# A change to a kernel

A Trainium2 kernel in Tile. Each change is traced through the code before it is run; then its result is given, and at the end why.

## The inputs

From the reference program:

~~~python
D_MODEL = 1024
BATCH = 1
SEQ = 256
DEPTH = 1
CHUNK = 64
Q_BLOCK = 128
SB_HEADS = 8
SB_HEAD_DIM = 64
SB_WIDTH = SB_HEADS * SB_HEAD_DIM
RW_HEADS = 8
RW_HEAD_DIM = 64
RW_WIDTH = RW_HEADS * RW_HEAD_DIM
W_LORA = 64
A_LORA = 64
G_LORA = 128
GN_EPS = RW_HEAD_DIM * 1e-5
N_BRANCH = 2
SB_COLS = 3 * SB_WIDTH
RW_COLS = 3 * RW_WIDTH + W_LORA + A_LORA + G_LORA
GATE_COLS = N_BRANCH * D_MODEL
IN_COLS = SB_COLS + RW_COLS + GATE_COLS
D_FF = ((8 * D_MODEL + 3 * 256 - 1) // (3 * 256)) * 256
RMS_EPS = 1e-6
MEM_LEN = 256
ATT_WIDTH = D_MODEL // 2
HEAD_DIM = 64
N_ATT_HEADS = ATT_WIDTH // HEAD_DIM
CONV_WIDTH = D_MODEL - ATT_WIDTH
CONV_K = 3
DILATED_PATTERNS = ((128, 1), (512, 4), (2048, 16))
N_MEM_HEADS = 4
MEM_HEAD_DIM = D_MODEL // N_MEM_HEADS
D_FF_2 = 4 * D_MODEL
NORM_EPS = 1e-6
NEG_INF = -1e30
IN_COLS_2 = 3 * ATT_WIDTH + 3 * CONV_WIDTH
_drawn_inputs = setup_inputs
def setup_inputs(seed=0):
    out = dict(first_inputs(seed))
    for name, value in second_inputs(seed + 1).items():
        if name != "x":
            out[name + "_2"] = value
    return out
def setup_inputs(seed=0):
    import zlib
    import numpy as np
    out = dict(_drawn_inputs(seed))
    spreads = {}
    factors = {'lnx_b': 4.558,
     'g_mix_2': 6.088,
     'g_attn_out_2': 8.0,
     'g_conv_out_2': 8.0,
     'g_xattn_2': 8.0,
     'g_mem_2': 8.0,
     'g_mlp_2': 7.439,
     'g_final_2': 2.725}
    for name, (base, spread) in spreads.items():
        noise = np.random.default_rng([zlib.crc32(name.encode()), seed]).standard_normal(out[name].shape)
        drawn = base * np.exp(spread * noise) if base else spread * noise
        out[name] = __import__('jax').numpy.asarray(drawn.astype(out[name].dtype))
    for name, factor in factors.items():
        out[name] = (out[name] * factor).astype(out[name].dtype)
    return out
~~~

## The kernel

This version passes the check below. Parts that the changes do not touch are left out, as marked.

~~~python
import math
from contextlib import ExitStack
import concourse.bass as bass
import concourse.tile as tile
from concourse import mybir
from concourse._compat import with_exitstack
F32 = mybir.dt.float32
F32R = mybir.dt.float32r
BF16 = mybir.dt.bfloat16
AF = mybir.ActivationFunctionType
ALU = mybir.AluOpType
AX = mybir.AxisListType
PSUM = bass.MemoryType.PSUM
DRAM = bass.MemoryType.DRAM
P = 128
T = 256
D = 1024
KC = D // P
KS = 4
FFN_FIRST = [("w_ffn_gate", 0), ("w_ffn_up", 0), ("w_ffn_gate", 1), ("w_ffn_up", 1)]
SW = KS * 256
AHEAD = 3
HD = 64
NH = 8
NP = NH // 2
CH = 64
FF = 2816
NEG = -1e30
EPS = 1e-6
PHASE = 192
GN_EPS = HD * 1e-5
VECS = [
# ... lines 33 to 37 left out
VOFF = {}
# ... lines 39 to 42 left out
NVEC = _o
CONSTS = [
# ... lines 45 to 48 left out
COFF = {}
# ... lines 50 to 53 left out
NCST = _o
NRES = COFF["eyeT"][0]
WEIGHTS = {
# ... lines 57 to 61 left out
}
def slabs(rows, cols, width=256):
    out, off, per = [], 0, SW // width
    for c in range(0, cols, width):
        for k in range(0, rows // P, per):
            m = min(per, rows // P - k)
            out.append((off, k, m, c))
            off += P * m * width
    return out
def width(name):
    return 256 if len(WEIGHTS[name]) < 3 else WEIGHTS[name][2]
def blocks(name):
    return -(-(WEIGHTS[name][0] // P) // (SW // width(name)))
class Net:
    def __init__(self, ctx, tc, io):
# ... lines 77 to 82 left out
        pool = lambda name, bufs=1, **k: ctx.enter_context(tc.tile_pool(name=name, bufs=bufs, **k))
        self.keep = pool("keep")
        self.cst = self.keep.tile([P, NRES], F32, name="cst")
        self.vec = self.keep.tile([P, NVEC], F32, name="vec")
        self.small = self.keep.tile([P, 8], F32, name="small")
        self.ones = self.keep.tile([P, P], F32, name="ones")
# ... lines 89 to 93 left out
        self.xh = acts.tile([P, KC, T], F32R, name="xh")
        self.xl = acts.tile([P, KC, T], F32R, name="xl")
        self.zh = acts.tile([P, NP, T], F32R, name="zh")
        self.zl = acts.tile([P, NP, T], F32R, name="zl")
    def shift(self, pool, bytes_):
        t = pool.tile([P, bytes_ // 4], F32, name="shift")
        self.nc.gpsimd.memset(t[:, 0:1], 0.0)
    def psum(self, ctx, **bufs):
        for k, b in bufs.items():
            p = ctx.enter_context(self.tc.tile_pool(name=f"{k}{b}", bufs=b, space=PSUM, reuse_waits="tile"))
            setattr(self, "p" + k, p)
    def c(self, name):
        o, n = COFF[name]
        return self.cst[:, o:o + n]
    def load_c(self, pool, name):
        o, w = COFF[name]
        t = pool.tile([P, w], F32, name=name)
        self.nc.scalar.dma_start(t, self.io["cst"][:, o:o + w])
        return t
    def v(self, name, i):
        o = VOFF[name] + i
        return self.vec[:, o:o + 1]
    def _chain(self, ins):
        if self.last_table is not None:
            self.tc.add_manual_dep(
                ins.ins, self.last_table.name,
                mybir.DependencyInfo(mybir.DependencyClass.NoSync, mybir.DependencyReason.DATA),
                reason="table order")
        self.last_table = ins.ins
    def table(self, name):
        self._chain(self.nc.scalar.preload_act_table_set(name))
    def act(self, out, in_, func, **k):
        self._chain(self.nc.scalar.activation(out, in_, func, **k))
    def weave(self, steps):
        self.side = iter(steps)
    def unweave(self):
        for _ in self.side:
            pass
        self.side = None
    def plan(self, *items):
        for name, groups in items:
            self.queue += [(name, g * blocks(name) + b) for g in groups for b in range(blocks(name))]
    def plan_together(self, *groups, then=()):
        for b in range(blocks(groups[0][0])):
            if b == 1:
                self.plan(*then)
            self.queue += [(name, g * blocks(name) + b) for name, g in groups]
    def fetch(self, ahead):
        while self.queue and len(self.ready) < ahead:
            name, i = self.queue.pop(0)
            self.ready.append((name, i, self.slab(name, i)))
    def slab(self, name, i):
# ... lines 146 to 148 left out
        raw = self.pr.tile([P, SW], F32, tag="wraw", name="wraw")
        hi = self.ph.tile([P, SW], F32R, tag="whi", name="whi")
        lo = self.pl.tile([P, SW], F32R, tag="wlo", name="wlo")
        nc.sync.dma_start(raw[:, :w], self.io[name][off:off + P * w].rearrange("(p n) -> p n", p=P))
        nc.scalar.copy(hi[:, :w], raw[:, :w])
        nc.vector.tensor_sub(lo[:, :w], raw[:, :w], hi[:, :w].bitcast(F32))
# ... lines 155 to 157 left out
    def group(self, name, g, xh, xl, tok=False, ps=None):
        ps = self.bank() if ps is None else ps
        for b in range(blocks(name)):
            self.block(ps, name, g, b, xh, xl, tok)
        return ps
    def together(self, groups, xh, xl, between=None):
        banks = [self.bank() for _ in groups]
        for b in range(blocks(groups[0][0])):
            if b == 1 and between is not None:
                between()
            for ps, (name, g) in zip(banks, groups):
                self.block(ps, name, g, b, xh, xl, False)
        return banks
    def tokens(self, name, g, xh, xl):
        banks = [self.bank().rearrange("p c t -> p (c t)") for _ in range(2)]
        per, count = blocks(name), WEIGHTS[name][0] // P
        for b in range(per):
            hi, lo, k0, m = self.next_slab(name, g * per + b)
            for t, ps in enumerate(banks):
                tt = slice(t * P, (t + 1) * P)
                for k in range(m):
                    kk = k0 + k
                    for i, (a, w) in enumerate(((xh, hi), (xh, lo), (xl, hi))):
                        self.mm(ps, a[:, kk, tt], w[:, k, :], start=kk == 0 and i == 0,
                                stop=kk == count - 1 and i == 2)
        return banks
    def next_slab(self, name, i):
        if self.side is not None:
            next(self.side, None)
        self.fetch(AHEAD)
        which, j, slab = self.ready.pop(0)
        assert (which, j) == (name, i), (which, j, name, i)
        return slab
    def bank(self):
        return self.pmm.tile([P, 2, T], F32, tag="mm", name="mm")
    def block(self, ps, name, g, b, xh, xl, tok):
# ... lines 194 to 198 left out
        for c in range(cols):
            cc = slice(c * P, (c + 1) * P)
            for k in range(m):
                for t, (w, a) in enumerate(((hi, xh), (hi, xl), (lo, xh))):
                    first = b == 0 and c == 0 and k == 0 and t == 0
                    last = b == per - 1 and c == cols - 1 and k == m - 1 and t == 2
                    if tok:
                        lhsT, rhs = a[:, k0 + k, cc], w[:, k, :]
                    else:
                        lhsT, rhs = w[:, k, cc], a[:, k0 + k, :]
                    self.nc.tensor.matmul(ps[:, c, :], lhsT, rhs, start=first, stop=last,
                                          skip_group_check=True)
    def ax(self, name):
        return self.pax.tile([P, 512], F32, tag="ax", name=name)
    def sx(self, name):
        return self.psx.tile([P, 512], F32, tag="sx", name=name)
    def zz(self, name):
        return self.pzz.tile([P, 2, 512], F32, tag="zz", name=name)
    def mm(self, out, lhsT, rhs, start=True, stop=True):
        self.nc.tensor.matmul(out, lhsT, rhs, start=start, stop=stop, skip_group_check=True)
    def split(self, src, hi, lo):
        self.nc.scalar.copy(hi, src)
        self.nc.vector.tensor_sub(lo, src, hi.bitcast(F32))
    def rstd(self, pool, src, width, tag, turned=False):
        return self.rstd_sum(pool, [self.squares(pool, src)], width, tag, turned=turned)
    def sumsq(self, pool, s, acc):
        sq = pool.tile([P, 2, T], F32, tag="t2", name="sq", bufs=self.t2)
        self.nc.scalar.activation(sq, s, AF.Square)
        if acc is None:
            return sq
        a2 = pool.tile([P, 2, T], F32, tag="t2", name="sqa", bufs=self.t2)
        self.nc.vector.tensor_add(a2, acc, sq)
        return a2
    def turns(self, ps):
        for i in range(4):
            self.nc.tensor.transpose(ps[:, T + i % 2 * P:T + (i % 2 + 1) * P], self.c("ident"), self.c("ident"))
    def rstd_sum(self, pool, parts, width, tag, square=None, turned=False):
        ps = self.ax("ssum")
        for i, p in enumerate(parts):
            self.mm(ps[:, :T], self.ones, p, start=i == 0)
        if turned:
            self.turns(ps)
        lg = pool.tile([P, T], F32, tag="t1", name="lg", bufs=1)
        r = pool.tile([P, T], F32, tag=tag, name=tag)
        self.act(lg, ps[:, :T], AF.Ln, bias=self.eps, scale=1.0 / width)
        self.act(r, lg, AF.Exp, scale=-0.5)
        if square is not None:
            self.act(square, lg, AF.Exp, scale=-1.0)
        return r
    def rstd_tok(self, pool, parts, width, square=None, out=None):
        pr = self.ax("rtok")
        for i, p in enumerate(parts):
            for t in range(2):
                self.mm(pr[:, t:t + 1], p[:, t * P:(t + 1) * P], self.ones[:, 0:1],
                        start=i == 0 and t == 0)
        rt = pool.tile([P, 2], F32, name="rt") if out is None else out
        self.act(rt, pr[:, 0:2], AF.Ln, bias=self.eps, scale=1.0 / width)
        if square is not None:
            self.act(square, rt, AF.Exp, scale=-1.0)
        self.act(rt, rt, AF.Exp, scale=-0.5)
        return rt
    def scaled(self, src, gname, hi, lo, first=0):
        for i, s in enumerate(src, first):
            for j in range(2):
                k, g = 2 * i + j, self.v(gname, 2 * i + j)
                self.nc.scalar.activation(hi[:, k, :], s[:, j, :], AF.Copy, scale=g)
                self.nc.vector.scalar_tensor_tensor(lo[:, k, :], s[:, j, :], g, hi[:, k, :].bitcast(F32),
                                                    op0=ALU.mult, op1=ALU.subtract)
    def squares(self, pool, src):
        acc = None
        for s in src:
            acc = self.sumsq(pool, s, acc)
        return self.folded(acc)
    def halves(self, pool, s):
        sq = self.sumsq(pool, s, None)
        return [sq[:, 0, :], sq[:, 1, :]]
    def folded(self, acc):
        self.nc.vector.tensor_add(acc[:, 0, :], acc[:, 0, :], acc[:, 1, :])
        return acc[:, 0, :]
    def normed(self, pool, src, r, gname, hi, lo):
        for i, s in enumerate(src):
            h = pool.tile([P, 2, T], F32, tag="t2", name="nh", bufs=self.t2)
            for j in range(2):
                self.nc.vector.scalar_tensor_tensor(
                    h[:, j, :], s[:, j, :], self.v(gname, 2 * i + j), r, op0=ALU.mult, op1=ALU.mult)
            self.split(h, hi[:, 2 * i:2 * i + 2, :], lo[:, 2 * i:2 * i + 2, :])
def staggered(count, *stages, apart=1):
    n = len(stages)
    for s in range(count + n - 1):
        for k, stage in zip(range(n - 1, -1, -1), stages):
            if 0 <= s - k < count:
                stage(s - k)
        for _ in range(apart):
            yield
def pair(t):
    return t.rearrange("p (o t) -> p o t", o=1).to_broadcast([P, 2, T])
def pairs(t):
    return [t[:, i:i + 2, :] for i in range(0, t.shape[1], 2)]
@with_exitstack
def network(ctx, tc, io, out):
    nc = tc.nc
# ... lines 300 to 323 left out
    n.plan(("w_up_2", range(4, 16)), ("w_down_2", range(2)))
    first(n)
    n.t2 = 5
    tmp = ctx.enter_context(tc.tile_pool(name="tmp", bufs=1, reuse_waits="tile"))
    n.psum(ctx, mm=4, ax=4)
    res = ctx.enter_context(tc.tile_pool(name="res", bufs=1, reuse_waits="tile"))
    n.x = res.tile([P, KC, T], F32, name="x")
    nc.scalar.dma_start(n.x.rearrange("p c t -> p (c t)"), io["x"])
    with ExitStack() as mid:
        mem = mid.enter_context(tc.tile_pool(name="mem", bufs=1, reuse_waits="tile"))
        kT = [mem.tile([P, KC, T], F32R, name=f"kT{i}") for i in range(2)]
        vm = [mem.tile([P, 2, D], F32R, name=f"vm{i}") for i in range(2)]
        with tc.tile_pool(name="wide", bufs=1, reuse_waits="tile") as wide:
# ... lines 337 to 346 left out
def first(n):
    nc, tc = n.nc, n.tc
    with ExitStack() as ctx:
        tmp = ctx.enter_context(tc.tile_pool(name="tmp1", bufs=1))
# ... lines 351 to 353 left out
        one = ctx.enter_context(tc.tile_pool(name="one", bufs=1))
        n.shift(one, 608)
        s4 = ctx.enter_context(tc.tile_pool(name="s4", bufs=14))
        dr = ctx.enter_context(tc.tile_pool(name="dr", bufs=1, space=DRAM))
        n.shift(ctx.enter_context(tc.tile_pool(name="gap", bufs=1)), 640)
        def S(name, *shape):
            return s4.tile([P, *(shape or (NP, T))], F32, tag="s4", name=name)
        def B(name, *shape):
            return b4.tile([P, *(shape or (NP, T))], F32, tag="b4", name=name)
        xin = [S("x0"), S("x1")]
        for i in range(2):
            nc.sync.dma_start(xin[i].rearrange("p c t -> p (c t)"), n.io["x"][:, i * 1024:(i + 1) * 1024])
            n.fetch(1)
        nc.scalar.dma_start(n.vec, n.io["vec"])
        n.table("natural_log_exp_and_others")
        xp = pairs(xin[0]) + pairs(xin[1])
        start = ExitStack()
        xg = start.enter_context(tc.tile_pool(name="xg", bufs=1))
        gh = xg.tile([P, KC, T], F32R, name="gh")
        gl = xg.tile([P, KC, T], F32R, name="gl")
# ... lines 374 to 381 left out
        omu = one.tile([P, 14], F32, name="omu")
        o = VOFF["mu_rw"]
        nc.vector.tensor_scalar(omu, n.vec[:, o:o + 14], -1.0, 1.0, op0=ALU.mult, op1=ALU.add)
        oka = one.tile([P, NP], F32, name="oka")
        o = VOFF["k_a"]
        nc.vector.tensor_scalar(oka, n.vec[:, o:o + NP], -1.0, 1.0, op0=ALU.mult, op1=ALU.add)
        pad = [one.tile([P, 2, 272], F32, tag="pad", name=f"pad{i}", bufs=2) for i in range(2)]
# ... lines 389 to 393 left out
        def shifted(g, dst, d0, scale=None, swapped=False):
# ... lines 395 to 400 left out
            y = tmp.tile([P, 2, T], F32, tag="c2", name="y", bufs=3) if swapped else out
# ... lines 402 to 416 left out
        shifted(0, xs, 0, r)
        nc.sync.dma_start(n.cst, n.io["cst"][:, :NRES])
        nc.sync.dma_start(lora, n.io["lora"])
        nc.sync.dma_start(gup, n.io["g_up"])
        nc.sync.dma_start(w0b, n.io["w0"].rearrange("(o f) -> o f", o=1).to_broadcast([P, 512]))
        kf = S("k")
        shifted(1, kf, 0, r)
# ... lines 424 to 426 left out
        b4 = ctx.enter_context(tc.tile_pool(name="b4", bufs=8))
# ... lines 428 to 430 left out
        for h in range(2):
            ps = n.ax("wraw")
            n.mm(ps, xs[0:64, 0, h * P:(h + 1) * P], lora[0:64, :])
            wr = tmp.tile([P, 512], F32, tag="c2", name="wr", bufs=3)
# ... lines 435 to 454 left out
        EP = s4.tile([P, 4 * NP, CH + 1], F32, tag="rv", name="EP", bufs=3)
        nc.vector.memset(EP[:, :, 0:1], 1.0)
        EN = S("EN")
# ... lines 458 to 472 left out
        pend = one.tile([P, NP, 4], F32, name="pend")
# ... lines 474 to 477 left out
        for i in range(2):
            ps = n.ax("kss")
            ksq = tmp.tile([P, 2, T], F32, tag="c2", name="ksq", bufs=3)
            nc.scalar.activation(ksq, kk[:, 2 * i:2 * i + 2, :], AF.Square)
            n.mm(ps, n.c("blk"), ksq)
            cl = tmp.tile([P, 2, T], F32, tag="c2", name="cl", bufs=3)
# ... lines 484 to 487 left out
        AR = [S(f"AR{h}", NP, 2, P) for h in range(2)]
# ... lines 489 to 501 left out
        KB = [S(f"KB{h}", NP, 2, 2, CH) for h in range(2)]
        RX = [S(f"R{h}", NP, 2, P) for h in range(2)]
        BK = [S(f"BK{h}", NP, 2, P) for h in range(2)]
# ... lines 505 to 520 left out
        rT, vT = (s4.tile([P, NP, T], F32, tag="rv", name=k, bufs=3) for k in "rv")
# ... lines 522 to 551 left out
        park = dr.tile([2, P, NP * T], F32, name="park")
        flat = lambda t: t.rearrange("p j c -> p (j c)")
        nc.sync.dma_start(park[0], flat(gT))
        nc.sync.dma_start(park[1], flat(gb))
        MG = [[S(f"MG{h}{q}", NP, 2, P) for q in range(2)] for h in range(2)]
        Y0 = S("Y0")
        scrM = dr.tile([2, NH, 4, 32, 32], F32, name="scrM")
        both = lambda c: n.c(c).rearrange("p (o x) -> p o x", o=1).to_broadcast([P, 2, 2 * P])
        for h in range(2):
            for q in range(2):
                pn = [n.ax("mgnh") for _ in range(2)]
                for i in range(2):
                    for c in range(2):
                        cc = slice(64 * c, 64 * c + 64)
                        for r_ in range(2):
                            rr = slice(64 * r_, 64 * r_ + 64)
                            o = pn[r_][:, i * T:(i + 1) * T].rearrange("p (a s) -> p a s", a=2)[:, :, cc]
                            n.mm(o, KB[h][rr, 2 * q + i, c].rearrange("p k s -> p (k s)"),
                                 AR[h][rr, 2 * q + i, :, cc], start=i == 0 and c == 0)
                nh = []
                for r_ in range(2):
# ... lines 573 to 575 left out
                    nh.append(tmp.tile([P, 2, 2, P], F32, tag="c2", name="nhm", bufs=3))
                    nc.vector.tensor_mul(nh[r_].rearrange("p i a s -> p i (a s)"), ps, both("kmask"))
                for b in range(4):
                    bb = slice(32 * b, 32 * b + 32)
                    nc.sync.dma_start(scrM[h, 4 * q:4 * q + 4, b].rearrange("u i t -> i u t"),
                                      MG[h][q][bb, :, 0, bb])
                psn = [n.sx("nv") for _ in range(2)]
                halves = [(i, r_, slice(64 * r_, 64 * r_ + 64)) for i in range(2) for r_ in range(2)]
                for i, r_, rr in halves:
                    n.mm(psn[i][:, rr], nh[r_][:, i, 0, :], Vt[:, h, 2 * q + i, rr], start=r_ == 0)
# ... lines 586 to 598 left out
        def sb_v(g):
            ps = n.group("w_sb", 4 + g, n.xh, n.xl, tok=True)
            nc.vector.tensor_copy(vs_[:, :, g * 256:(g + 1) * 256], ps)
        Q = s4.tile([P, 2, 528], F32, tag="rv", name="Q", bufs=3)
        qf = Q.rearrange("p g x -> p (g x)")
        for e in range(2):
            nc.sync.dma_start(qf[64 * e:64 * e + 64, :1024], scrM.rearrange("h u b i t -> (h u b) (i t)"))
        nc.vector.memset(qf[:, 0:1024:33], 1.0)
        diag = Q[:, :, :512].rearrange("p g (i t) -> p g i t", t=32)
        TF = one.tile([P, 2, 272], F32, tag="pad", name="TF", bufs=2)
        aux = one.tile([P, 2, 272], F32, tag="pad", name="aux", bufs=2)
        tf = TF.rearrange("p g x -> p (g x)")
        nc.gpsimd.memset(tf, 0.0)
        for e in range(2):
            for g in range(2):
                o = 272 * g + 8 * e
                nc.gpsimd.memset(tf[64 * e:64 * e + 64, o:o + 33 * 7 + 1:33], 1.0)
        tri = TF[:, :, :256].rearrange("p g (r t) -> p g r t", t=32)
        for t in range(1, 16):
            pr = tmp.tile([P, 2, 8, 16], F32, tag="c2", name="pr", bufs=3)
            q = diag[:, :, 0:t + 1, t:t + 1].rearrange("p g i o -> p g o i").to_broadcast([P, 2, 8, t + 1])
            nc.vector.tensor_mul(pr[:, :, :, :t + 1], tri[:, :, :, :t + 1], q)
            nc.vector.tensor_reduce(tri[:, :, :, t:t + 1], pr[:, :, :, :t + 1], axis=AX.X, op=ALU.add)
        scrX = dr.tile([64, 2, 128], F32, name="scrX")
        own, wq = (aux[:, g, :128].rearrange("p (r t) -> p r t", t=16) for g in range(2))
        nc.scalar.copy(own, tri[:, 1, :, :16])
        low16 = S("low16", 16, 16)
        for e in range(2):
            nc.sync.dma_start(scrX[:, e, :], own[64 * e:64 * e + 64].rearrange("p r t -> p (r t)"))
        for e in range(2):
            nc.sync.dma_start(low16[64 * e:64 * e + 64].rearrange("p i t -> p (i t)"),
                              scrX.rearrange("x e y -> x (e y)"))
        full = tf[:, :512].rearrange("p (g r t) -> p g r t", g=2, t=32)
        square = qf[:, :512].rearrange("p (i t) -> p i t", t=32)[:, :, 16:]
        def rows(dst, left, right):
            for r in (0, 4):
                pr = S("prw", 4, 16, 16)
                nc.vector.tensor_mul(
                    pr, left[:, r:r + 4, :].rearrange("p r (o i) -> p r o i", o=1).to_broadcast([P, 4, 16, 16]),
                    right.rearrange("p (o i) t -> p o t i", o=1).to_broadcast([P, 4, 16, 16]))
                nc.vector.tensor_reduce(dst[:, r:r + 4, :].rearrange("p r (t o) -> p r t o", o=1), pr,
                                        axis=AX.X, op=ALU.add)
        rows(wq, full[:, 0, :, :16], square)
        rows(full[:, 0, :, 16:], wq, low16)
        scrT = dr.tile([2, NH, 4, 32, 32], F32, name="scrT")
        sT = scrT.rearrange("h u b (g e r) t -> e (h u b) g (r t)", g=2, e=2)
        for e in range(2):
            nc.sync.dma_start(sT[e], tf[64 * e:64 * e + 64, :512].rearrange("p (g x) -> p g x", g=2))
        TT = [S(f"TT{h}", NH, P) for h in range(2)]
        low = n.c("low32").rearrange("p (o c) -> p o c", o=1).to_broadcast([P, NP, P])
        for h in range(2):
            nc.gpsimd.memset(TT[h], 0.0)
            for b in range(4):
                bb = slice(32 * b, 32 * b + 32)
                nc.sync.dma_start(TT[h][bb, :, bb], scrT[h, :, b, :, :].rearrange("u i t -> i u t"))
            for q in range(2):
                nc.vector.tensor_mul(MG[h][q][:, :, 0, :], MG[h][q][:, :, 0, :], low)
        sbf = tmp.tile([P, 384], F32, tag="t30", name="sbf", bufs=4)
        o, w = COFF["sbmask"]
        nc.scalar.dma_start(sbf, n.io["cst"][:, o:o + w])
        sbm = one.tile([P, 384], BF16, name="sbm")
        nc.scalar.copy(sbm, sbf)
        idb = one.tile([P, P], BF16, name="idb")
        nc.scalar.copy(idb, n.c("ident"))
        sh = b4.tile([P, NP, T], F32R, tag="b4", name="sh")
        sl = b4.tile([P, NP, T], F32R, tag="b4", name="sl")
        pz, zm = {}, {}
        half = [slice(64 * r_, 64 * r_ + 64) for r_ in range(2)]
        def sb_scores(j):
            p = pz[j] = n.zz("pz")
            for o, kc, qc in ((slice(0, T), slice(0, P), slice(0, T)), (slice(T, T + P), slice(P, T), slice(P, T))):
                for r_, rr in enumerate(half):
                    n.mm(p[:, r_, o], ks[rr, j, kc], qs[rr, j, qc], start=kc.start == 0)
            for r_ in range(2):
                n.mm(p[:, r_, :384], idb, sbm, start=False)
            z = tmp.tile([P, 2, 384], F32, tag="t30", name="zm", bufs=4)
            ab = tmp.tile([P, 2, 384], F32, tag="t30", name="ab", bufs=4)
            nc.scalar.activation(ab, p[:, :, :384], AF.Abs)
            n.act(ab, ab, AF.Exp, scale=-1.0)
            n.act(ab, ab, AF.Ln, bias=n.one)
            nc.vector.scalar_tensor_tensor(z, p[:, :, :384], 0.0, ab, op0=ALU.max, op1=ALU.add)
            zm[j] = z, ab
        def sb_weights(j):
            p, (z, ab) = pz[j], zm[j]
            for r_ in range(2):
                n.mm(p[:, r_, :384], n.c("suffix"), z[:, r_, :], start=False)
            for r_ in range(2):
                n.mm(p[:, r_, P:T], n.c("negones"), z[:, r_, T:384], start=False)
            n.act(ab, p[:, :, :384], AF.Exp)
        def sb_values(j):
            wt = zm[j][1]
            po = n.sx("po")
            for t, o, wc in ((0, slice(0, T), slice(0, T)), (1, slice(P, T), slice(T, 384))):
                for r_, rr in enumerate(half):
                    i = 2 * j + r_
                    n.mm(po[rr, o], vs_[:, t, 64 * i:64 * i + 64], wt[:, r_, wc], start=t == 0)
            of = tmp.tile([P, T], F32, tag="c2", name="of", bufs=3)
            nc.vector.tensor_copy(of, po[:, :T])
            n.split(of, sh[:, j, :], sl[:, j, :])
        early.close()
        n.psum(sb, zz=2, sx=2)
        n.weave(staggered(NP, sb_values, sb_weights, sb_scores, apart=2))
        sb_v(0)
        sb_v(1)
        gr = [B(f"gate{i}") for i in range(4)]
        def gate(g, final):
            i, h = g // 2, 2 * (g % 2)
            ps = n.group("w_gate", g, n.xh, n.xl)
            if final:
                sig(g, ps)
            else:
                nc.scalar.copy(gr[i][:, h:h + 2, :], ps)
        def sig(g, src=None):
            i, h = g // 2, 2 * (g % 2)
            for c in range(2):
                o = gr[i][:, h + c, :]
                n.act(o, o if src is None else src[:, c, :], AF.Sigmoid, bias=n.v("b_gate", 2 * g + c))
        for g in range(4):
            gate(g, False)
        n.unweave()
        sb.close()
        n.psum(late, ax=6)
        n.table("sigmoid_and_others")
        for g in range(4):
            sig(g)
        SA = [s4.tile([P, 2, NP, P], F32, tag="rv", name=f"SA{i}", bufs=3) for i in range(3)]
        Sd = [SA[i][:, 0] for i in range(3)]
        Ac = [SA[i][:, 1] for i in range(2)]
        for i in range(3):
            nc.gpsimd.memset(SA[i][:, :2 if i < 2 else 1], 0.0)
        def solve(h):
            X, px, xs, ys = RX[h], {}, {}, {}
            for q in range(2):
                px[q] = n.ax("px")
                for i in range(4):
                    u = 4 * q + i
                    n.mm(px[q][:, i * P:(i + 1) * P].rearrange("p (a s) -> p a s", a=2),
                         TT[h][:, u, :], X[:, u // 2, :, 64 * (u % 2):64 * (u % 2) + 64],
                         start=i == 0)
                xs[q] = tmp.tile([P, 4, P], F32, tag="c2", name="x0", bufs=3)
                (nc.vector.tensor_copy if q else nc.scalar.copy)(
                    xs[q].rearrange("p i s -> p (i s)"), px[q])
            yield
            for q in range(2):
                py = n.ax("py")
                for i in range(4):
                    n.mm(py[:, i * P:(i + 1) * P], MG[h][q][:, i, 0, :], xs[q][:, i, :], start=i == 0)
                ys[q] = tmp.tile([P, 4, P], F32, tag="t30", name="y1", bufs=4)
                (nc.vector.tensor_copy if q else nc.scalar.copy)(
                    ys[q].rearrange("p i s -> p (i s)"), py)
            yield
            for q in range(2):
                for i in range(4):
                    n.mm(px[q][:, i * P:(i + 1) * P], TT[h][:, 4 * q + i, :], ys[q][:, i, :], start=False)
                src = px[q].rearrange("p (j r a s) -> p j r a s", j=2, r=2, a=2)
                for i in range(2):
                    for r_ in range(2):
                        (nc.scalar.copy if r_ else nc.vector.tensor_copy)(
                            X[:, 2 * q + i, :, 64 * r_:64 * r_ + 64], src[:, i, r_])
            yield
            pg = n.ax("pg")
            py = n.ax("pgu")
            for j in range(NP):
                for a, ps in enumerate((pg, py)):
                    for r_, rr in enumerate(half):
                        n.mm(ps[rr, j * P:(j + 1) * P], X[:, j, a, rr],
                             MG[h][j // 2][:, 2 * (j % 2) + r_, 1, :], start=j == 0)
            hh = slice(h * P, (h + 1) * P)
            nc.vector.tensor_sub(AR[h][:, :, 1, :], AR[h][:, :, 1, :],
                                 pg.rearrange("p (j s) -> p j s", j=NP))
            nc.vector.tensor_add(Y0[:, :, hh], py.rearrange("p (j s) -> p j s", j=NP), Y0[:, :, hh])
        e64 = n.c("eye64").rearrange("p (o s) -> p o s", o=1).to_broadcast([P, NP, CH])
        def state(c, prev):
            h, cc = c // 2, slice(CH * (c % 2), CH * (c % 2) + CH)
            oc = slice(CH - CH * (c % 2), P - CH * (c % 2))
            X = RX[h]
            pb, pk = n.ax("pb"), n.ax("pk")
            if prev is not None:
                pa = n.ax("pa")
            for j in range(NP):
                jj = slice(j * P, (j + 1) * P)
                n.mm(pk[:, jj], BK[h][oc, j, 1, :], Vt[oc, h, j, :], start=j == 0)
                n.mm(pb[:, jj], BK[h][cc, j, 0, :], X[cc, j, 1, :], start=j == 0)
                if prev is not None:
                    n.mm(pa[:, jj], X[cc, j, 0, :], BK[h][cc, j, 0, :], start=j == 0)
            if prev is not None:
                for r_, rr in enumerate(half):
                    nc.vector.tensor_sub(
                        Ac[c - 1][rr, :, rr], e64[rr],
                        pa[rr, :].rearrange("p (j s) -> p j s", j=NP)[:, :, rr])
                for j in range(NP):
                    n.mm(pb[:, j * P:(j + 1) * P], Ac[c - 1][:, j, :], prev[:, j, :], start=False)
            for r_, rr in enumerate(half):
                part = lambda p: p[rr, :].rearrange("p (j s) -> p j s", j=NP)[:, :, rr]
                nc.scalar.copy(Sd[c][rr, :, rr], part(pk))
# ... lines 794 to 796 left out
        def outputs(h):
            cs = [c for c in (2 * h, 2 * h + 1) if c > 0]
            ps = n.ax("ys")
            w = len(cs) * CH
            tt = slice(cs[0] * CH, (h + 1) * P)
            for j in range(NP):
                for i, c in enumerate(cs):
                    n.mm(ps[:, j * w + i * CH:j * w + (i + 1) * CH], Sd[c - 1][:, j, :],
                         AR[h][:, j, 1, (c % 2) * CH:(c % 2 + 1) * CH], start=j == 0 and i == 0)
            nc.vector.tensor_add(Y0[:, :, tt], ps[:, :NP * w].rearrange("p (j s) -> p j s", j=NP),
                                 Y0[:, :, tt])
# ... lines 808 to 834 left out
        def normalized():
            n.table("natural_log_exp_and_others")
            yc, gw, gb = S("yc"), S("gw"), S("gb")
            nc.sync.dma_start(flat(gw), park[0])
            nc.sync.dma_start(flat(gb), park[1])
            oh, ol = norm["o"] = [s4.tile([P, NP, T], F32R, tag="s4", name=k) for k in ("oh", "ol")]
            pv = {}
            for i in range(2):
                ii = slice(2 * i, 2 * i + 2)
                ps = n.ax("mean")
                n.mm(ps, n.c("blk"), Y0[:, ii, :])
# ... lines 846 to 848 left out
                sq = tmp.tile([P, 2, T], F32, tag="c2", name="ysq", bufs=3)
# ... lines 850 to 852 left out
            for i in range(2):
                ii = slice(2 * i, 2 * i + 2)
                yi = yc[:, ii, :]
                ps = n.ax("var")
                n.mm(ps, n.c("blk"), pv[i])
                lv = tmp.tile([P, 2, T], F32, tag="t30", name="lgv", bufs=4)
# ... lines 859 to 863 left out
                n.split(yi, oh[:, ii, :], ol[:, ii, :])
            yield
        n.weave(recurrence())
        for g in range(4, 8):
            gate(g, True)
        for g in range(4):
            ps = n.group("w_sb_out", g, sh, sl)
            o = gr[g // 2][:, 2 * (g % 2):2 * (g % 2) + 2, :]
            nc.vector.tensor_mul(o, ps, o)
        n.unweave()
        late.close()
        n.psum(ctx, ax=3, mm=3)
        oh, ol = norm["o"]
        for g in range(4):
            ps = n.group("w_rw_out", g, oh, ol)
            gg = slice(2 * (g % 2), 2 * (g % 2) + 2)
            t = tmp.tile([P, 2, T], F32, tag="t2", name="mt", bufs=n.t2)
            nc.vector.tensor_mul(t, ps, gr[2 + g // 2][:, gg, :])
            nc.vector.tensor_add(t, t, gr[g // 2][:, gg, :])
            hi, lo = (n.zh, n.zl) if g < 2 else (n.xh, n.xl)
            n.split(t, hi[:, 2 * g:2 * g + 2, :], lo[:, 2 * g:2 * g + 2, :])
def branch_add(n, tmp, pool, w, hi, lo, gname, filler, after, side=False):
    nc = n.nc
    f = pool.tile([P, KC, T], F32, tag="f", name="f")
    acc = None
    banks = n.together([(w, g) for g in range(4)], hi, lo) if side else None
    for g in range(4):
        ps = banks[g] if side else n.group(w, g, hi, lo)
        if g < 3:
            acc = n.sumsq(tmp, ps, acc)
        else:
            parts = [n.folded(acc)] + n.halves(tmp, ps)
        for c in range(2):
            nc.scalar.activation(f[:, 2 * g + c, :], ps[:, c, :], AF.Copy, scale=n.v(gname, 2 * g + c))
    r = pair(n.rstd_sum(tmp, parts, D, "rs"))
    filler()
    for i, (a, b) in enumerate(zip(pairs(f), pairs(n.x))):
        nc.vector.tensor_mul(a, a, r)
        nc.vector.tensor_add(b, b, a)
        n.scaled([b], after, n.xh, n.xl, i)
def plain_add(n, w, hi, lo, between=None):
    for g, ps in enumerate(n.together([(w, g) for g in range(4)], hi, lo, between)):
        n.nc.vector.tensor_add(n.x[:, 2 * g:2 * g + 2, :], ps, n.x[:, 2 * g:2 * g + 2, :])
def ffn(n, tmp, wide, filler):
    nc, tc = n.nc, n.tc
    with tc.tile_pool(name="ffn", bufs=1, reuse_waits="tile") as pool:
        rs = []
        banks = n.together(FFN_FIRST, n.xh, n.xl, lambda: rs.append(
            pair(n.rstd_sum(tmp, [n.squares(tmp, pairs(n.x))], D, "rs", turned=True))))
        r = rs[0]
        n.table("silu_and_others")
        fh = pool.tile([P, FF // P, T], F32R, name="fh")
        fl = pool.tile([P, FF // P, T], F32R, name="fl")
        for g in range(FF // 256):
            pg = banks[2 * g] if g < 2 else n.group("w_ffn_gate", g, n.xh, n.xl)
            s = tmp.tile([P, 2, T], F32, tag="t2", name="s", bufs=n.t2)
            nc.vector.tensor_mul(s, pg, r)
            n.act(s, s, AF.Silu)
            pu = banks[2 * g + 1] if g < 2 else n.group("w_ffn_up", g, n.xh, n.xl)
            m = tmp.tile([P, 2, T], F32, tag="t2", name="m", bufs=n.t2)
            nc.vector.tensor_mul(m, pu, r)
            nc.vector.tensor_mul(m, m, s)
            n.split(m, fh[:, 2 * g:2 * g + 2, :], fl[:, 2 * g:2 * g + 2, :])
        n.table("natural_log_exp_and_others")
        branch_add(n, tmp, wide, "w_ffn_down", fh, fl, "norm_ffn_post", filler, "g_mix_2")
def memory(n, mem, wide, tmp, kT, vm):
    nc = n.nc
    m = wide.tile([P, KC, T], F32, tag="f", name="mraw")
    nc.scalar.dma_start(m.rearrange("p c t -> p (c t)"), n.io["mem"])
    mh = mem.tile([P, KC, T], F32R, name="memh")
    ml = mem.tile([P, KC, T], F32R, name="meml")
    n.scaled(pairs(m), "g_mem_2", mh, ml)
    acc = n.squares(tmp, pairs(m))
    r = pair(n.rstd_sum(mem, [acc], D, "rk"))
    rt = n.rstd_tok(mem, [acc], D, out=n.small[:, 4:6])
    def kv(g, ps=None):
        ps = n.group("w_kv_mem_2", g, mh, ml, tok=g >= 4, ps=ps)
        if g < 4:
            k = tmp.tile([P, 2, T], F32, tag="t2", name="k", bufs=n.t2)
            nc.vector.tensor_mul(k, ps, r)
            n.split(k, kT[0][:, 2 * g:2 * g + 2, :], kT[1][:, 2 * g:2 * g + 2, :])
        else:
            cc = slice((g - 4) * 256, (g - 3) * 256)
            for t in range(2):
                nc.scalar.activation(vm[0][:, t, cc], ps[:, t, :], AF.Copy, scale=rt[:, t:t + 1])
                nc.vector.scalar_tensor_tensor(vm[1][:, t, cc], ps[:, t, :], rt[:, t:t + 1],
                                               vm[0][:, t, cc].bitcast(F32), op0=ALU.mult, op1=ALU.subtract)
    return kv
def hybrid(n, tmp, kv):
    nc, tc = n.nc, n.tc
    with ExitStack() as ctx:
        pool = ctx.enter_context(tc.tile_pool(name="hyb", bufs=1, reuse_waits="tile"))
        yh = pool.tile([P, KC, T], F32R, name="yh")
        yl = pool.tile([P, KC, T], F32R, name="yl")
        r2 = pool.tile([P, T], F32, name="r2")
        rs = []
        def norms():
            acc = n.squares(tmp, pairs(n.x))
            rs.append(pair(n.rstd_sum(pool, [acc], D, "rm", r2)))
            rs.append(n.rstd_tok(pool, [acc], D))
        banks = n.together([("w_in_2", g) for g in range(4)], n.xh, n.xl, norms)
        r, rt = rs
        q = pool.tile([P, NP, T], F32, name="q2")
        k = pool.tile([P, NP, T], F32, name="k2")
        v = pool.tile([P, 2, 512], F32, name="v2")
# ... lines 969 to 973 left out
        at = pool.tile([P, NP, T], F32, name="at")
        dil = n.load_c(pool, "dil").rearrange("p (h s) -> p h s", h=2)
        ws, wts = {}, {}
        half = [slice(64 * r_, 64 * r_ + 64) for r_ in range(2)]
        def scores(j):
            pz = [n.ax("pz") for _ in range(2)]
            for o, qc, kc in ((slice(0, P), slice(0, P), slice(0, P)), (slice(P, P + T), slice(P, T), slice(0, T))):
                for r_, rr in enumerate(half):
                    n.mm(pz[r_][:, o], q[rr, j, qc], k[rr, j, kc], start=o.start == 0)
            w = ws[j] = pool.tile([P, 2, 384], F32, tag="t30", name="w", bufs=3)
            st = pool.tile([P, 2, 8], F32, tag="st2", name="st2", bufs=2)
            parts = [(r_, h, slice(P * h, P + T * h)) for r_ in range(2) for h in range(2)]
            for r_, h, cols in parts:
                wc, sc = w[:, r_, cols], st[:, r_, :]
# ... lines 988 to 994 left out
        def turned(j):
            wt = wts[j] = pool.tile([P, 2, 384], F32, tag="t30", name="wt2", bufs=3)
            for r_ in range(2):
                pt = n.ax("pt")
                for b in range(3):
                    nc.tensor.transpose(pt[:, b * P:(b + 1) * P], ws[j][:, r_, b * P:(b + 1) * P], n.c("ident"))
                nc.scalar.copy(wt[:, r_, :], pt[:, :384])
        def values(j):
            wt = wts[j]
            po = n.bank().rearrange("p c t -> p (c t)")
            for t, o, wc in ((0, slice(0, T), slice(0, T)), (1, slice(P, T), slice(T, 384))):
                for r_, rr in enumerate(half):
                    i = 2 * j + r_
                    n.mm(po[rr, o], v[:, t, 64 * i:64 * i + 64], wt[:, r_, wc], start=t == 0)
            nc.vector.tensor_copy(at[:, j, :], po[:, :T])
        def dilated():
            yield from staggered(NP, values, turned, scores, apart=2)
            ra = n.rstd(tmp, pairs(at), 512, "ra", turned=True)
            n.normed(tmp, pairs(at), ra, "g_attn_out_2", yh, yl)
            yield
        n.weave(dilated())
# ... lines 1016 to 1020 left out
        bg = pool.tile([P, NP, T], F32, name="bg")
        cg = pool.tile([P, NP, T], F32, name="cg")
        u = pool.tile([P, NP, T + 2], F32, name="u")
        cv = pool.tile([P, NP, T], F32, name="cv")
# ... lines 1025 to 1031 left out
        for g in range(2):
            gg = slice(2 * g, 2 * g + 2)
            ps = n.group("w_in_2", 10 + g, n.xh, n.xl)
            nc.vector.tensor_mul(u[:, gg, 2:], ps, cg[:, gg, :])
# ... lines 1036 to 1043 left out
        def conv_norm():
            rc = n.rstd(tmp, pairs(cv), 512, "rs", turned=True)
            kv(4, n.ax("kv").rearrange("p (c t) -> p c t", c=2))
            n.normed(tmp, pairs(cv), rc, "g_conv_out_2", yh[:, NP:, :], yl[:, NP:, :])
        plain_add(n, "w_out_2", yh, yl, conv_norm)
def cross(n, tmp, kT, vm, kv):
    nc, tc = n.nc, n.tc
    with ExitStack() as ctx:
        pool = ctx.enter_context(tc.tile_pool(name="xat", bufs=1, reuse_waits="tile"))
        oh = pool.tile([P, KC, T], F32R, name="xoh")
        ol = pool.tile([P, KC, T], F32R, name="xol")
        n.scaled(pairs(n.x), "g_xattn_2", n.xh, n.xl)
        rs = []
        banks = n.together([("w_q_mem_2", h) for h in range(4)], n.xh, n.xl, lambda: rs.append(
            n.rstd_tok(pool, [n.squares(tmp, pairs(n.x))], D)))
        rt, = rs
        rn = pool.tile([P, 2], F32, name="rn")
        nc.vector.tensor_scalar(rn, rt, -1.0, None, op0=ALU.mult)
        qh, ql, ws, wts = {}, {}, {}, {}
        for h in range(4):
            qh[h] = pool.tile([P, 2, T], F32R, tag="qh", name="qh", bufs=4)
            ql[h] = pool.tile([P, 2, T], F32R, tag="ql", name="ql", bufs=4)
# ... lines 1066 to 1068 left out
        def three(o, terms):
            m = [(a, b) for ah, al, bh, bl in terms for a, b in ((ah, bh), (ah, bl), (al, bh))]
            return [(o, a, b) for a, b in m]
        def scores(h):
            pz = n.ax("pz")
            for t in range(2):
                tt = slice(t * P, (t + 1) * P)
                for i, (o, a, b) in enumerate(three(pz[:, t * T:(t + 1) * T], [
                        (qh[h][:, c, tt], ql[h][:, c, tt], kT[0][:, 2 * h + c, :], kT[1][:, 2 * h + c, :])
                        for c in range(2)])):
                    n.mm(o, a, b, start=t == 0 and i == 0)
            st = pool.tile([P, 8], F32, tag="st", name="st", bufs=4)
            w = ws[h] = tmp.tile([P, 2, T], F32, tag="t2", name="w", bufs=n.t2)
# ... lines 1082 to 1092 left out
        def turned(h):
            pt = n.ax("pt")
            for s in range(2):
                for t in range(2):
                    nc.tensor.transpose(pt[:, s * T + t * P:s * T + (t + 1) * P],
                                        ws[h][:, t, s * P:(s + 1) * P], n.c("ident"))
            wts[h] = [pool.tile([P, 2, T], F32R, tag=f"xw{i}", name=f"xw{i}", bufs=2) for i in range(2)]
            pt = pt.rearrange("p (s t) -> p s t", s=2)
            nc.scalar.copy(wts[h][0], pt)
            nc.vector.tensor_sub(wts[h][1], pt, wts[h][0].bitcast(F32))
        def values(h):
            po = n.ax("po")
            for c in range(2):
                cc = slice(h * 256 + c * P, h * 256 + (c + 1) * P)
                for i, (o, a, b) in enumerate(three(po[:, c * T:(c + 1) * T], [
                        (vm[0][:, s, cc], vm[1][:, s, cc], wts[h][0][:, s, :], wts[h][1][:, s, :])
                        for s in range(2)])):
                    n.mm(o, a, b, start=c == 0 and i == 0)
            po = po.rearrange("p (c t) -> p c t", c=2)
            hh = slice(2 * h, 2 * h + 2)
            nc.scalar.copy(oh[:, hh, :], po)
            nc.vector.tensor_sub(ol[:, hh, :], po, oh[:, hh, :].bitcast(F32))
        def attention():
            for steps in ([(scores, 0)], [(turned, 0), (scores, 1)], [(values, 0), (turned, 1), (scores, 2)],
                          [(values, 1), (turned, 2), (scores, 3)], [], [(values, 2), (turned, 3)], [],
                          [(values, 3)]):
                for f, h in steps:
                    f(h)
                yield
# ... lines 1122 to 1126 left out
def mlp(n, tmp, out):
    nc, tc = n.nc, n.tc
    with ExitStack() as ctx:
        pool = ctx.enter_context(tc.tile_pool(name="mlp", bufs=1, reuse_waits="tile"))
        n.shift(pool, 512)
        ah = pool.tile([P, 32, T], F32R, name="ah")
        al = pool.tile([P, 32, T], F32R, name="al")
        n.scaled(pairs(n.x), "g_mlp_2", n.xh, n.xl)
        gf = pool.tile([P, D], F32, name="gf")
        r2 = pool.tile([P, 2], F32, name="r2")
        xt = pool.tile([P, 2, D], F32, name="xt")
        def norm():
            n.rstd_tok(pool, [n.squares(tmp, pairs(n.x))], D, square=r2)
        def turned():
            for f in range(2):
# ... lines 1142 to 1157 left out
        for g in range(16):
            ps = banks[g] if g < 4 else n.group("w_up_2", g, n.xh, n.xl)
            a = tmp.tile([P, 2, T], F32, tag="t2", name="a", bufs=n.t2)
            nc.scalar.activation(a, ps, AF.Relu)
            m = tmp.tile([P, 2, T], F32, tag="t2", name="m", bufs=n.t2)
# ... lines 1163 to 1165 left out
        o = pool.tile([P, 2, D], F32, name="o")
        st = pool.tile([P, 2, 4], F32, name="fst")
        for g in range(2):
            gg = slice(g * 512, (g + 1) * 512)
            for t, ps in enumerate(n.tokens("w_down_2", g, ah, al)):
                y = xt[:, t, gg]
                nc.vector.scalar_tensor_tensor(y, ps, r2[:, t:t + 1], y, op0=ALU.mult, op1=ALU.add)
                sq = tmp.tile([P, 512], F32, tag="t2", name="sq", bufs=n.t2)
                nc.scalar.activation(sq, y, AF.Square, accum_out=st[:, t, g:g + 1])
                nc.vector.tensor_mul(o[:, t, gg], y, gf[:, gg])
        for t in range(2):
# ... lines 1177 to 1180 left out
            for f in range(2):
# ... lines 1182 to 1184 left out
                else:
                    nc.scalar.activation(oo, oo, AF.Copy, scale=s[:, 3:4])
                nc.sync.dma_start(out[t * P:(t + 1) * P, f * 512:(f + 1) * 512], oo)
def constants():
    import numpy as np
# ... lines 1190 to 1193 left out
    same = i[:, None] // 64 == i[None, :] // 64
# ... lines 1195 to 1199 left out
    c["suffix"] = np.where(i[:, None] >= i[None, :], f(-1), f(0))
    c["negones"] = np.full((P, P), -1, f)
    tri = np.where(i[:, None] < i[None, :], f(0), f(NEG))
    c["sbmask"] = np.concatenate([tri, np.zeros((P, P), f), tri], 1)
# ... lines 1204 to 1209 left out
    c["eye64"] = np.tile(np.eye(64, dtype=f), (2, 1))
# ... lines 1211 to 1216 left out
def arrays_of(inputs):
# ... lines 1218 to 1223 left out
    mu = g["mu_rw"].reshape(-1)
    lo = slice(1536, 1792)
    order = lambda t: np.concatenate([t[..., lo], t[..., 512:1024], t[..., 0:512], t[..., 1024:1536]], -1)
    vecs = dict(g)
# ... lines 1228 to 1248 left out
def kernel(**inputs):
# ... lines 1250 to 1254 left out
    for name, a in arrays_of(inputs).items():
        arrays[f"in_{name}"] = a
        io[name] = nc.dram_tensor(f"in_{name}", a.shape, mybir.dt.from_np(a.dtype), kind="ExternalInput").ap()
    out = nc.dram_tensor("out_0", (T, D), F32, kind="ExternalOutput").ap()
# ... lines 1259 to 1263 left out
~~~

## The check

Each version is built for the chip and then run in the instruction-level simulator with its race detector on. The run must end, and the outputs must be finite and agree with the reference within bounds. A version can fail by a data race, a semaphore race, a deadlock, NaN or inf, wrong values, a read of memory that it has not written, or a refusal by the build. The simulator fills memory that was never written with NaN and refuses most reads of bytes that still belong to an earlier tile. Tile gives a tile its slot at its first write; tiles of one tag take their slots in the order in which the code first writes them, while other ready work may be reordered; a deadlock over slots is found when the kernel is built.

## Change 1, to the kernel above

~~~diff
--- before.py
+++ after.py
@@ -639,20 +639,22 @@
                 nc.vector.tensor_reduce(dst[:, r:r + 4, :].rearrange("p r (t o) -> p r t o", o=1), pr,
                                         axis=AX.X, op=ALU.add)
         rows(wq, full[:, 0, :, :16], square)
-        rows(full[:, 0, :, 16:], wq, low16)
         scrT = dr.tile([2, NH, 4, 32, 32], F32, name="scrT")
         sT = scrT.rearrange("h u b (g e r) t -> e (h u b) g (r t)", g=2, e=2)
-        for e in range(2):
-            nc.sync.dma_start(sT[e], tf[64 * e:64 * e + 64, :512].rearrange("p (g x) -> p g x", g=2))
         TT = [S(f"TT{h}", NH, P) for h in range(2)]
         low = n.c("low32").rearrange("p (o c) -> p o c", o=1).to_broadcast([P, NP, P])
         for h in range(2):
             nc.gpsimd.memset(TT[h], 0.0)
-            for b in range(4):
-                bb = slice(32 * b, 32 * b + 32)
-                nc.sync.dma_start(TT[h][bb, :, bb], scrT[h, :, b, :, :].rearrange("u i t -> i u t"))
             for q in range(2):
                 nc.vector.tensor_mul(MG[h][q][:, :, 0, :], MG[h][q][:, :, 0, :], low)
+        def inverted():
+            rows(full[:, 0, :, 16:], wq, low16)
+            for e in range(2):
+                nc.sync.dma_start(sT[e], tf[64 * e:64 * e + 64, :512].rearrange("p (g x) -> p g x", g=2))
+            for h in range(2):
+                for b in range(4):
+                    bb = slice(32 * b, 32 * b + 32)
+                    nc.sync.dma_start(TT[h][bb, :, bb], scrT[h, :, b, :, :].rearrange("u i t -> i u t"))
         sbf = tmp.tile([P, 384], F32, tag="t30", name="sbf", bufs=4)
         o, w = COFF["sbmask"]
         nc.scalar.dma_start(sbf, n.io["cst"][:, o:o + w])
@@ -715,6 +717,8 @@
                 n.act(o, o if src is None else src[:, c, :], AF.Sigmoid, bias=n.v("b_gate", 2 * g + c))
         for g in range(4):
             gate(g, False)
+            if g == 1:
+                inverted()
         n.unweave()
         sb.close()
         n.psum(late, ax=6)
~~~

### Trace

1. The diff, in order.
 - Hunk 1a removes `rows(full[:, 0, :, 16:], wq, low16)` from its place after the first `rows`. It touches TF (tag `pad`), aux, low16 and two `prw` tiles (tag `s4`).
 - Hunk 1b removes the two `sT[e]` DMAs from tf to DRAM scrT.
 - Hunk 1c removes the eight DMAs from scrT into TT. The two `memset(TT[h])` and the four MG multiplications by `low` stay.
 - Hunk 1d adds `inverted()`, holding the three removed pieces in the same order.
 - Hunk 2 calls `inverted()` after `gate(1, False)`, before `n.unweave()`, `sb.close()` and the recurrence. No shape, index or semaphore is written by hand.

2. Data order of the moved pieces. `inverted()` reads `full`, which is a view of tf, along with `wq` (a view of aux) and `low16`. All three are written before the definition: tri by the t loop, wq by the first `rows`, low16 by the two scrX DMAs. Inside `inverted()` the order is rows, then the sT writes, then the scrT reads into TT. Tile draws the RAW edges through tf, scrT and TT. The Trainium skill says that a DMA which reads what an earlier one wrote needs the first one's completion semaphore, and Tile generates these. `memset(TT[h], 0.0)` comes before the DMAs into TT in program order, so the WAW edge is also drawn. The names `sT`, `tf`, `wq`, `low16`, `TT` and `scrT` are bound in the enclosing function before the call. No race and no unwritten read arises here.

3. Do TF and aux keep their bytes until the later call? They carry tag `pad`, bufs=2. The printed earlier holders are pad0 and pad1, and no later tile of tag `pad` is printed in `first`. Part of recurrence is left out, but it runs after the call anyway. This closes.

4. The MG multiplications by `low` used to follow the scrT DMAs in code, yet they share no buffer with them. The scrM DMAs that read MG come earlier in code. solve reads MG later. This closes.

5. Slots of tag `s4`. `s4 = ... bufs=14`, and `S(...)` always uses tag `s4`. `rows` allocates `pr = S("prw", 4, 16, 16)` for r = 0 and r = 4, that is 1024 floats per partition, a full slot each. The question is how many slots are held when the second `rows` runs, before the change and after it. The tiles whose last readers lie in the recurrence are:
 - AR0, AR1: `AR[h][:, :, 1, :]` is updated in solve and read in outputs (2).
 - RX0, RX1: `X = RX[h]` in solve and state (2, total 4).
 - BK0, BK1: read in state, also with `X[cc, j, 1, :]` (2, total 6).
 - MG00, MG01, MG10, MG11: read in solve (4, total 10).
 - Y0: read and written in solve and outputs, `Y0[:, :, hh]` (1, total 11).
 
 KB0 and KB1 are last read in the printed code by the `mgnh` matmuls, so they are free by then. low16 adds one, total 12.

6. Before the change the second `rows` had 12 held plus two slots for prw, exactly 14. After the reduction of r = 4, the prw tiles and low16 are all released, and TT0 and TT1 take two of those slots: 11 + 2 = 13. That order works with 14 slots.

7. After the change, first `rows(wq, ...)`: 12 held, prw for r = 0 and r = 4 take slots 13 and 14. Their reductions into wq finish and both release. Then `nc.gpsimd.memset(TT[h], 0.0)` is the first write of TT0 and TT1, which take those two slots: 12 + 2 = 14. low16 is still held, because its reader, the second `rows`, has moved later in code.

8. Then `inverted()` starts: `pr = S("prw", 4, 16, 16)` for r = 0 needs a fifteenth slot at `nc.vector.tensor_mul(pr, ...)`. Which of the 14 holders can be released first?
 - low16 is read by this very multiplication and by the one for r = 4, so its release follows prw.
 - TT0 and TT1 have the moved DMAs and solve as later accessors. The DMAs read scrT, which is written from tf, which the second `rows` completes.
 - MG, RX and Y0 have accessors in solve, whose `px` matmuls read TT. Even the py matmul that reads MG needs xs, which comes from px.
 - AR: the subtraction in solve needs pg, which needs the solved X.
 - BK: state's `pb` matmul is a reader beside X, which is RX after solve.
 
 Every holder's release stands behind the multiplication that lacks a slot. The wait closes on itself.

9. Could slot order rescue it? Tiles of one tag are first written in code order, and TT0 and TT1 come before the later prw tiles, so prw cannot take a slot ahead of them. Reordering other ready work does not help, since nothing that is ready frees an `s4` slot: the `w_gate` groups and the stick-breaking steps use sh, sl, gr (tag `b4`), `t30` and PSUM.

10. Is the count sure? First writes of RX and Y0 lie partly in left-out lines. X is read at the first matmuls of solve and Y0 is read as an addend in solve. A printed write of Y0 before that does not exist, so it is filled in an unprinted line; the likely place is the h, q loop, where the `nv` products are formed and the `Y0 = S("Y0")` line stands just ahead. If Y0 were first written only in the left-out part of recurrence, the held count would be 13 and prw could still cycle in the fourteenth slot. Any further held `s4` tile, such as Vt if it is one, would make matters worse; the two-prw picture of step 6 is then only one prw at a time. The pool size of 14 agrees exactly with the count of 12 + 2, which supports Y0 being held.

11. Remaining places. Hunk 2 places the call between two gate groups while the woven steps run. The vector and DMA work there uses no PSUM bank, so no bank conflict is added. The operands are the same as before the move, legal for VectorE and for the sync queue. Had slots sufficed, `solve` comes after `inverted()`, so values would agree.

12. Weighing. Data order and operand rules close in steps 2 to 4 and 11. Step 8 gives a cycle over the 14 `s4` slots: TT0 and TT1 are written early while low16 is still live, so the second pair of prw tiles has no slot. It does not depend on the schedule. The forecast is a deadlock over slots, found when the kernel is built; the one reservation is the unprinted first write of Y0.

Verdict before the run: it deadlocks (chance of passing: 8 in 100).

### Result

The version deadlocked.

~~~text
DeadlockException: Deadlock detected!
Tile TT1_1324 (needed by I-1328, InstMemset from kernel.py::647) is waiting for a slot of tag 's4' of pool 's4' (bufs=14); all of that tag's slots are held by AR0_486, AR1_487, BK0_504, BK1_505, MG00_860, MG01_861, MG10_862, MG11_863, R0_502, R1_503, TT0_1323, Vt_822, Y0_864, low16_1311.
Tile whi_2580 (needed by I-2583, InstTensorCopy from kernel.py::153) is waiting for a slot of tag 'whi' (without tag= or offset=, a tile's tag is its name) of pool 'whi' (bufs=4); all of that tag's slots are held by whi_2437, whi_2469, whi_2508, whi_2544.
Tile wraw_2764 (needed by I-2767, InstDMACopy from kernel.py::152) is waiting for a slot of tag 'wraw' (without tag= or offset=, a tile's tag is its name) of pool 'wraw' (bufs=3); all of that tag's slots are held by wraw_2579, wraw_2615, wraw_2734.
If the tiles on a line above must be live at the same time, raise bufs= for their tag or give some of them another tag.
  line 1263, in kernel: with tile.TileContext(nc) as tc:
~~~

## Trying a fix

Step 12 names the cause: TT takes slots while low16 lives. Vt_822, left open in step 10, makes thirteen holders; TT0_1323 is the fourteenth, so TT1_1324 waits at line 647. A repair must put both first writes after the second `rows`, with low16 released; the call stays between gates.

~~~diff
--- before.py
+++ after.py
@@ -645,5 +645,4 @@
         low = n.c("low32").rearrange("p (o c) -> p o c", o=1).to_broadcast([P, NP, P])
         for h in range(2):
-            nc.gpsimd.memset(TT[h], 0.0)
             for q in range(2):
                 nc.vector.tensor_mul(MG[h][q][:, :, 0, :], MG[h][q][:, :, 0, :], low)
@@ -653,4 +652,5 @@
                 nc.sync.dma_start(sT[e], tf[64 * e:64 * e + 64, :512].rearrange("p (g x) -> p g x", g=2))
             for h in range(2):
+                nc.gpsimd.memset(TT[h], 0.0)
                 for b in range(4):
                     bb = slice(32 * b, 32 * b + 32)
~~~

Twelve long-lived tiles and low16 leave one slot, through which both prw tiles of the second `rows` pass in turn. Then low16 and the last prw free two slots for TT0 and TT1, filling exactly 14. Each memset still precedes its DMAs, and solve comes later. No spare slot remains, and the whi and wraw waits might hide a second cycle, but the printed steps between need no s4 tile, so a pass is likely. Chance of passing: 90 in 100.

The patched version passed the check.

The run confirms that the order `rows`, `memset`, DMAs fits bufs=14 and that the `whi` and `wraw` lines hid no second cycle; the patched version was not run on a chip. The patch cures the fault for the check and keeps the late `inverted()`. It gives up the early zeroing of TT. "A repair must" is too strong: bufs=16 would also give `prw` a slot, its space untested, and the message also offers another tag for some of the tiles.

## Why change 1 failed

The rule that decides the case comes from the check's description: tiles of one tag are first written in code order. The second `rows` first writes its `prw` tiles after TT1 in that order, and it is also the last reader of low16. So TT1 waits for low16, low16 for the second `rows`, and its `prw` for a slot behind TT1. Before the change the second `rows` stood ahead of both `memset` calls, which protected these lines.

On a chip. The build stops while the instructions are being ordered, so no program exists and nothing reaches a chip.

The trace in hindsight. The cause is right in kind; the tile named is not. Steps 7 to 9 decided it: low16 stays live past the TT writes.

Step 5, "total 12": Vt was missed; it is 13.
Step 6, "exactly 14" and "11 + 2 = 13": 13 held leave one slot for `prw` at a time, and 12 + 2 = 14 afterwards.
Step 7, "take slots 13 and 14" and "12 + 2 = 14": with 13 held, the two `prw` tiles of the first `rows` use the one free slot in turn; 13 + 2 = 15, so TT1 does not fit.
Step 8, "needs a fifteenth slot", said of `prw`: TT1 is the fifteenth.
Step 10, "agrees exactly with the count of 12 + 2": that sum left out Vt.
Step 12, "TT0 and TT1 are written early": only TT0 got a slot.

Step 10's guesses on Y0 and Vt rested on left-out lines; the message shows both held.

To carry over. When a tile's last reader is moved later past the first writes of other tiles of its tag, count the slots held at each of those first writes and at each first write of that tag that the moved reader needs, every long-lived tile included. Where the count passes bufs, check whether every release that could free a slot stands behind that first write.
